# A change to a kernel

A Trainium2 kernel in raw Bass. Each change is traced through the code before it is run; then its result is given, and at the end why.

## The inputs

From the reference program:

~~~python
D_MODEL = 1024
BATCH = 1
SEQ = 128
DEPTH = 1
DEC_BATCH = 1
DEC_SEQ = 512
PAST_LEN = 128
F32 = jnp.float32
GRID_W = 64
EPS = 1e-6
FNET_W = 256
FNET_GROUPS = 4
LRU_W = 256
LRU_BLOCKS = 4
LRU_CONV = 4
LRU_C = 8.0
SC_W = 256
SC_CONV = 3
MLA_HEADS = 8
Q_LORA = 384
KV_LORA = 256
NOPE = 64
ROPE = 32
V_DIM = 64
QK_DIM = NOPE + ROPE
MLA_OUT = MLA_HEADS * V_DIM
N_FREQ = ROPE // 4
ROPE_BASE = 10000.0
ATTN_SCALE = QK_DIM ** -0.5
Q_BLOCK = 128
N_BRANCH = 4
IN_WIDTHS = (FNET_W, LRU_W, LRU_W, SC_W, SC_W, SC_W, Q_LORA, KV_LORA, ROPE)
D_IN = FNET_W + 2 * LRU_W + 3 * SC_W + Q_LORA + KV_LORA + ROPE
N_GROUPS = 4
EXP_PER_GROUP = 8
N_EXPERTS = N_GROUPS * EXP_PER_GROUP
TOP_K = 2
D_EXPERT = 256
kernel_name = 'hybrid_diffusion_prefix_trunk_step'
~~~

The reference program's inputs, by name, type and shape:

~~~text
x_prompt: float32 [1, 128, 1024]
x_sample: float32 [1, 512, 1024]
cache_ckv: float32 [1, 1, 128, 256]
cache_krope: float32 [1, 1, 128, 32]
state_rglru: float32 [1, 1, 2, 256]
c: float32 [1, 1024]
c_ctx: float32 [1024]
norm1_g: float32 [1, 1024]
norm2_g: float32 [1, 1024]
w_ada: float32 [1, 1024, 6144]
b_ada: float32 [1, 6144]
w_in: float32 [1, 1024, 2208]
lru_conv: float32 [1, 4, 256]
lru_wa: float32 [1, 2, 4, 64, 64]
lru_ba: float32 [1, 2, 256]
lru_wx: float32 [1, 2, 4, 64, 64]
lru_bx: float32 [1, 2, 256]
lru_lam: float32 [1, 2, 256]
sc_conv: float32 [1, 3, 256]
g_qa: float32 [1, 384]
w_qb: float32 [1, 384, 8, 96]
g_kva: float32 [1, 256]
w_kvb: float32 [1, 256, 8, 128]
g_qn: float32 [1, 96]
g_kn: float32 [1, 96]
w_pf: float32 [1, 256, 1024]
w_pl: float32 [1, 256, 1024]
w_ps: float32 [1, 256, 1024]
w_pm: float32 [1, 512, 1024]
w_gate: float32 [1, 1024, 4096]
w_out: float32 [1, 1024, 1024]
w_gr: float32 [1, 1024, 4]
b_gr: float32 [1, 4]
w_er: float32 [1, 1024, 32]
b_er: float32 [1, 32]
w1: float32 [1, 32, 1024, 256]
w3: float32 [1, 32, 1024, 256]
w2: float32 [1, 32, 256, 1024]
~~~

## The kernel

This version passes the check below. Parts that the changes do not touch are left out, as marked.

~~~python
from contextlib import ExitStack
import numpy as np
import concourse.bass as bass
from concourse import mybir
P = 128
D = 1024
KD = D // P
NLAT = 512
NCTX = 128
NT = NLAT + NCTX
TT = NT // P
LT = NLAT // P
# ... lines 13 to 21 left out
QKV = QL + KVL + ROPE
# ... lines 23 to 27 left out
NG, NE8, NE = 4, 8, 32
FE = 256
C = 80
NX = (2 * NT - 1) // C
CHUNKS = NE + NX
SLOTS = CHUNKS * C
LOGITS = NG + NE
# ... lines 35 to 43 left out
EW = KD * 2 * FE + 2 * D
# ... lines 45 to 62 left out
TINY, NTINY = columns([("ss1", TT), ("ss2", TT), ("ssq", 2 * TT), ("sskr", KT), ("rs", 16), ("mhalf", 10),
                       ("sp4", 4), ("nsp4", 4), ("lm", 4), ("lr", 4), ("ls", 4), ("lp", 4), ("lq", 4), ("hb", 8),
                       ("fin", 4), ("gcol", 1), ("mx", 2), ("nmx", 2), ("rsum", 2), ("rinv", 2), ("wt", 2 * TT),
                       ("pause", 4)])
# ... lines 67 to 83 left out
RING_USES += ["win0", "ada4", "win1", "ada5", "win2", "ada6", "dft", "ada7", "qkvA", "qkvB"]
RING_USES += [f"ada{i}" for i in range(8, ADA_CHUNKS)] + ["wkv", "wq"]
RING_USES += [f"gate{i}" for i in range(KD)] + ["woutA", "woutB"]
# ... lines 87 to 92 stand in the diff
    with ctx:
        def sb(name, n, dt=F32):
            return ctx.enter_context(nc.sbuf_tensor(name, [P, n], dt))
        def sem(name):
            return ctx.enter_context(nc.semaphore(name))
        def view(t, at, *shape):
            v = t[:, at:at + int(np.prod(shape))]
            if len(shape) == 1:
                return v
            names = "abcd"[:len(shape)]
            return v.rearrange(f"p ({' '.join(names)}) -> p {' '.join(names)}",
                               **{x: s for x, s in zip(names[1:], shape[1:])})
# ... lines 105 to 114 stand in the diff
        r_a = sb("r_a", H * KEYS)
        xtok = view(r_a, 0, TT, D)
        kT = view(r_a, 0, H, KEYS)
        r_b = sb("r_b", KD * NT)
        adarow = view(r_b, 0, 4 * D)
        qT = view(r_b, 0, H, NT)
        merged = view(r_b, 0, KD, NT)
        h2T = view(r_b, 0, KD, NT)
        y_sb = view(r_b, 0, 2, D)
        xgT = view(r_b, 2 * D, 2, KD, C)
# ... lines 125 to 134 left out
        wexp = [r_a[:, 0:EW], r_c[:, 0:EW]]
# ... lines 136 to 138 left out
        hT = view(r_t, 0, 2, 2, C)
        gate_e = view(r_t, 4 * C, 2, 2, C)
        sqbuf = sb("sqbuf", H * QK)
        r_v = sb("r_v", 5 * QKV)
# ... lines 143 to 148 stand in the diff
        ckvT = view(sb("r_ckv", 2 * KEYS), 0, 2, KEYS)
        r_d = sb("r_d", 4 * NT)
        af = view(r_d, 0, TT, 512)
# ... lines 152 to 157 left out
        r_s = sb("r_s", 4 * D)
# ... lines 159 to 163 left out
        acc = view(r_v, 0, NT)
        gtmp = sqbuf[:, 0:NT]
        g1_row, a2_row, b2_row, g2_row = (view(r_y, 0, 2, D), view(r_s, 0, 2, D), view(r_s, 2 * D, 2, D),
                                          view(r_d, 0, 2, D))
        lruw = view(sb("lruw", 8 * P), 0, 8, P)
        w_r = view(sb("w_r", KD * LOGITS), 0, KD, LOGITS)
# ... lines 170 to 179 left out
        ones = sb("ones", P)
        ints = sb("ints", 3 * TT + NX + 1 + CHUNKS + 3, I32)
        slots = ints[:, 0:2 * TT]
        tok_id = ints[:, 2 * TT:3 * TT]
        xinfo = ints[:, 3 * TT:3 * TT + NX + 1]
        tok0 = 3 * TT + NX + 1
        chunk_tok = ints[:, tok0:tok0 + CHUNKS]
        now_tok = [ints[:, tok0 + CHUNKS + i:tok0 + CHUNKS + i + 1] for i in range(2)]
        xtok_id = ints[:, tok0 + CHUNKS + 2:tok0 + CHUNKS + 3]
        R = {}
        at = 0
        for n, w in (("lg", TT * LOGITS), ("e4", TT * NG), ("q4", TT * NG), ("og", TT * NG), ("mul", TT * NE),
                     ("ein", TT * NE8), ("q8", TT * NE8), ("o1", TT * NE8), ("o2", TT * NE8), ("m1", TT * NE),
                     ("m2", TT * NE), ("msum", TT * NE), ("pre", TT * NE), ("t3", TT * NE), ("gmax", TT),
                     ("gw", TT), ("mm", TT), ("v1", TT), ("v2", TT), ("ed", TT), ("sl", TT), ("n", NE), ("ovn", NE),
                     ("incl", NE), ("db", NE), ("one", NE), ("cmp", NX * NE), ("xe", NX)):
            R[n] = (at, at + w)
            at += w
        assert at <= 5 * QKV
        def r(name):
            return r_v[:, R[name][0]:R[name][1]]
        def r3(name, n):
            return r(name).rearrange("p (t n) -> p t n", n=n)
# ... lines 203 to 208 left out
        def tiny(name, i=0, n=None):
            lo, hi = TINY[name]
            return tinys[:, lo + i:(lo + i + n) if n else hi]
        def spread(ap, axis, n):
            v = ap.unsqueeze(axis)
            shape = list(v.shape)
            shape[axis] = n
            return v.broadcast_to(shape)
        ident, tri = const("ident"), const("tri")
        ssq = tiny("ssq").rearrange("p (t k) -> p t k", k=2)
        rs = tiny("rs").rearrange("p (b h) -> p b h", b=2)
        rows_d = nc.dram_tensor("rows_scratch", [8, D], F32, kind="Internal").ap()
        h2_d = nc.dram_tensor("h2_scratch", [NT, D], F32, kind="Internal").ap()
        table_d = nc.dram_tensor("table_scratch", [SLOTS, 1], I32, kind="Internal").ap()
        y_d = nc.dram_tensor("y_scratch", [SLOTS, D], F32, kind="Internal").ap()
# ... lines 224 to 274 left out
        s_mdone = sem("merged_ready")
        s_wo = sem("wout_filled")
        s_x1 = sem("x1_ready")
        s_sq2 = sem("x1_squares")
        s_r2 = sem("rstd2_ready")
        s_h2 = sem("h2_ready")
        s_h2d = sem("h2_stored")
        s_ht = sem("h2T_filled")
        s_htd = sem("h2T_ready")
        s_lg = sem("logits_filled")
        s_ract = sem("router_exp")
        s_rexp = sem("router_exp_in")
        s_part = sem("router_parts")
        s_onehot = sem("onehot_ready")
        s_pre = sem("prefix_filled")
        s_slot = sem("slots_ready")
        s_yzero = sem("y_zeroed")
# ... lines 292 to 302 left out
        s_e1 = sem("expert_gated")
        s_hT = sem("hidden_ready")
        s_Y = sem("y_filled")
# ... lines 306 to 312 stand in the diff
        x_T, x_Td, x_A, x_th, x_g, x_h = (sem("x_filledT"), sem("x_readyT"), sem("x_hidden"), sem("x_tanh"),
                                          sem("x_gated"), sem("x_hiddenT"))
        x_Y, x_yd, x_st = sem("x_yfilled"), sem("x_ytaken"), sem("x_stored")
# ... lines 316 to 318 left out
            def step(ins):
                n[0] += 1
                ins.then_inc(s, 1)
                eng.wait_ge(s, n[0])
            return step
        def take(eng, name):
            eng.wait_ge(filled, filled_count(name))
            return psum[:, JOB[name] % 4, :]
# ... lines 327 to 331 left out
        def ring_wait(eng, name):
            n = USE[name]
            eng.wait_ge(ring_loaded[n % 2], 16 * (n // 2 + 1))
            return wring[n % 2]
        block = ctx.enter_context(nc.Block())
        @block.sync
        def _(sp):
# ... lines 339 to 391 left out
            sp.dma_start(out["krope"], kr_tok[:, LT, :]).then_inc(s_out, 16)
# ... lines 393 to 396 left out
            for s in range(2):
                sp.dma_start(wexp[s][:, 0:W13], a["w_e"][s, :, 0:W13]).then_inc(w13_loaded[s], 16)
                sp.dma_start(wexp[s][:, W13:EW], a["w_e"][s, :, W13:EW]).then_inc(w2_loaded[s], 16)
            with sp.Fori(2, KD - 1, 2) as m:
# ... lines 401 to 403 left out
            for i in range(2):
                sp.wait_ge(s_R, 4 * (KD - 1 + i))
                n = USE["woutA"] + i
# ... lines 407 to 409 left out
            load("xres", x1, x_dram)
            for i, (n, dst) in enumerate((("g1r", g1_row), ("a2r", a2_row), ("b2r", b2_row), ("g2r", g2_row))):
# ... lines 412 to 418 stand in the diff
                .then_inc(s_tab[0], 16)
            sp.dma_start(chunk_tok[0:C, 2:CHUNKS], table_d.rearrange("(c p) a -> p (c a)", p=C)[:, 2:CHUNKS],
                         allow_slow_non_contiguous=True) \
                .then_inc(s_tab[1], 16)
            def store_y(c, s):
                sp.wait_ge(s_ya, c + (s + 3))
                sp.wait_ge(s_yd, c + (s + 3))
                sp.dma_start(y_d.rearrange("(c p) d -> c p d", p=C)[bass.ds(c + s, 1), :, :]
                             .rearrange("a p d -> (a p) d"), y_sb[0:C, s, :]).then_inc(y_stored[s], 16)
            def expert_part(e, s, lo, hi, done):
                sp.dma_start(wexp[s][:, lo:hi], a["w_e"][bass.ds(e, 1), :, lo:hi].rearrange("a p n -> (a p) n")) \
# ... lines 430 to 437 left out
            with sp.Fori(0, NE - 5, 2) as c:
# ... lines 439 to 446 left out
            store_y(NE - 4, 1)
            for s in range(2):
# ... lines 449 to 466 stand in the diff
            sp.wait_ge(s_out, 16 * (3 + TT))
        @block.tensor
        def _(pe):
            mm, flip = nc.tensor.matmul, nc.tensor.transpose
            def begin(name):
# ... lines 472 to 474 left out
                return psum[:, n % 4, :]
            def both(o, w, x, **flags):
                mm(o[:, 0:NLAT], w, x[:, 0:NLAT], **flags)
                return mm(o[:, NLAT:NT], w, x[:, NLAT:NT], **flags)
            def modulation(ch):
                w = ring_wait(pe, f"ada{ch}").rearrange("p (k n) -> p k n", k=KD)
                o = begin(f"ar{ch}")
                for k in range(KD):
                    ins = mm(o[0:2, 0:512], scond[:, k, :], w[:, k, :], start=(k == 0), stop=(k == KD - 1))
                ins.then_inc(filled, 1)
            def modulation_T(name, first, last):
                o = begin(name)
                wait_drained(pe, *[f"ar{ch}" for ch in range(first, last)])
                for m in range(4 * (last - first)):
                    ins = flip(o[:, 2 * m:2 * m + 2], adarow[0:2, m * P:(m + 1) * P], ident[0:2, 0:2])
# ... lines 490 to 501 left out
            def wide_z(name):
                i = Z_NAMES.index(name)
                w = ring_wait(pe, f"win{i // 4}").rearrange("p (j k n) -> p j k n", j=4, k=KD)
# ... lines 505 to 538 left out
            w = ring_wait(pe, "dft").rearrange("p (t s n) -> p t s n", t=LT, s=2)
# ... lines 540 to 550 left out
            def qkv(t):
                o = begin(f"qkv{t}")
                for k in range(KD):
                    w = ring_wait(pe, "qkvA" if k < 4 else "qkvB")[:, (k % 4) * QKV:(k % 4 + 1) * QKV]
# ... lines 555 to 575 left out
            flip(o[0:8 * KD, 0:P], rowsrc.rearrange("p i k -> p (i k)"), ident).then_inc(filled, 1)
            def keys_values(t):
# ... lines 578 to 581 left out
                w = ring_wait(pe, "wkv")[:, 0:2 * D].rearrange("p (k n) -> p k n", k=2)
# ... lines 583 to 587 left out
            def queries(t):
                o = begin(f"q{t}")
                w = ring_wait(pe, "wq")[:, 0:3 * H * QK].rearrange("p (k n) -> p k n", k=3)
# ... lines 591 to 626 left out
            for i, (h, t) in enumerate(UNITS):
# ... lines 628 to 639 left out
                for j, kt in enumerate(keys):
                    ins = mm(psum[:, 3, (i % 2) * 512:(i % 2) * 512 + VD], probT[:, i % 2, j * P:(j + 1) * P],
# ... lines 642 to 644 left out
            for p in range(4):
                for t in range(TT):
                    ins = flip(psum[:, p, t * P:(t + 1) * P], o_tok[:, t, p * P:(p + 1) * P], ident)
# ... lines 648 to 652 left out
            with pe.Fori(0, KD - 1, 2) as m:
                for s in range(2):
# ... lines 655 to 657 left out
                    for b, (lo, hi) in enumerate(BRANCH):
                        og, ob = psum[:, (2 * b) % 4, :], psum[:, (2 * b + 1) % 4, :]
                        pe.wait_ge(s_gth, m * 4 + (4 * s + b + 1))
                        for k in range(KD):
                            ins = both(og, w[:, b, k, :], h1T[:, k, :], start=(k == 0), stop=(k == KD - 1))
                        ins.then_inc(s_G, 1)
                        pe.wait_ge(s_mrg, m * 4 + (4 * s + b + 1))
# ... lines 665 to 703 stand in the diff
                    for k in range(KD):
                        ins = mm(psum[:, 1, s * 512 + f * C:s * 512 + (f + 1) * C], wv[:, k, f * P:(f + 1) * P], xgT[:, s, k, :],
                                 start=(k == 0), stop=(k == KD - 1))
                return ins
            def project(w, s, y):
                w2 = w[:, W13:EW].rearrange("p (k n) -> p k n", k=2)
                for k in range(2):
                    for n in range(2):
                        ins = mm(y[0:C, n * 512:(n + 1) * 512], hT[:, s, k, :], w2[:, k, n * 512:(n + 1) * 512],
                                 start=(k == 0), stop=(k == 1))
                return ins
            def chunk_T(s):
                for k in range(KD):
                    ins = flip(psum[:, 0, k * P:k * P + C], xg[0:C, s, k * P:(k + 1) * P], ident[0:C, 0:C])
                return ins
            def first_product(c, s):
                pe.wait_ge(w13_loaded[1 - s], c * 8 + 16 * (s + 1))
                pe.wait_ge(s_xTd, c + (s + 2))
                hidden(wexp[1 - s], 1 - s).then_inc(s_A, 1)
            def last_product(c, s):
# ... lines 724 to 727 left out
                project(wexp[s], s, psum[:, 2 + s, :]).then_inc(s_Y, 1)
            pe.wait_ge(s_slot, 2)
            pe.wait_ge(xg_loaded[0], 16)
            chunk_T(0).then_inc(s_xT, 1)
            pe.wait_ge(w13_loaded[0], 16)
            pe.wait_ge(s_xTd, 1)
            hidden(wexp[0], 0).then_inc(s_A, 1)
            pe.wait_ge(xg_loaded[1], 16)
            chunk_T(1).then_inc(s_xT, 1)
            with pe.Fori(0, NE - 3, 2) as c:
                for s in range(2):
                    first_product(c, s)
                    pe.wait_ge(xg_loaded[s], c * 8 + 32)
                    chunk_T(s).then_inc(s_xT, 1)
                    last_product(c, s)
            first_product(NE - 2, 0)
            last_product(NE - 2, 0)
            last_product(NE - 2, 1)
            pe.wait_ge(s_ya, NE + 2)
# ... lines 747 to 761 stand in the diff
            A = nc.scalar.activation
            act.wait_ge(loaded["cond"], 16)
            A(scond, cond, ACT.Tanh, scale=0.5).then_inc(s_aact, 1)
            act.wait_ge(s_lam, 1)
            A(tiny("lr"), tiny("lm"), ACT.Exp, scale=-1.0).then_inc(s_aact, 1)
            act.wait_ge(loaded["x"], 16)
            for t in range(TT):
                if t:
                    act.wait_ge(s_sq1, t)
                A(sqx, xtok[:, t, :], ACT.Square, scale=D ** -0.5, accum_out=tiny("ss1", t, 1)).then_inc(s_sq1, 1)
            def take_rows(ch):
                A(adarow[0:2, ch % 4 * 512 + 2048 * (ch >= 8):ch % 4 * 512 + 2048 * (ch >= 8) + 512],
                  take(act, f"ar{ch}")[0:2, 0:512], ACT.Copy).then_inc(drain(f"ar{ch}"), 1)
# ... lines 775 to 777 left out
            for k in range(0, KD, 2):
                o = take(act, f"xt{k}")
                A(h1T[:, k, 0:NLAT], o[:, 0:NLAT], ACT.Identity, bias=ada[:, k, 0:1], scale=mod1[:, k, 0:1])
                A(h1T[:, k, NLAT:NT], o[:, NLAT:NT], ACT.Identity, bias=ada[:, k, 1:2],
                  scale=mod1[:, k, 1:2]).then_inc(drain(f"xt{k}"), 1)
            def copy_z(n):
                o = take(act, n)
                kind, j = n[:-1], int(n[-1])
                if kind == "xl":
                    A(xl_pad[:, j, XLAT:XLAT + NLAT], o[:, 0:NLAT], ACT.Copy)
                    A(xl_pad[:, j, XCTX:XCTX + NCTX], o[:, NLAT:NT], ACT.Copy).then_inc(drain(n), 1)
# ... lines 789 to 793 left out
            def lru_act(n):
# ... lines 795 to 806 left out
                A(lt[:, 3, :], lt[:, 2, :], ACT.Square).then_inc(s_lact, 1)
            def lru_root(n):
                act.wait_ge(s_ldve, 3 * n + 1)
                A(lt[:, 3, :], lt[:, 3, :], ACT.Sqrt, scale=0.25).then_inc(s_lact, 1)
# ... lines 811 to 821 left out
            for j in range(2):
                act.wait_ge(s_gpoly, j + 1)
                A(yf[:, j, :], yf[:, j, :], ACT.Tanh, scale=GELU_C).then_inc(s_gtanh, 1)
# ... lines 825 to 842 left out
            def keys_act(t):
# ... lines 844 to 846 left out
                A(sqbuf[:, 0:H * NOPE], o[:, 0:H * NOPE], ACT.Square).then_inc(s_kss, 1)
                A(v_sb[:, t, :], o[:, 512:1024], ACT.Copy).then_inc(drain(f"vk{t}"), 1)
# ... lines 849 to 852 left out
            def queries_act(t):
                o = take(act, f"q{t}")
                act.wait_ge(s_krs, KT + t)
                A(sqbuf[:, :], o[:, 0:H * QK], ACT.Square).then_inc(s_kss, 1)
# ... lines 857 to 867 left out
            def exps(i):
# ... lines 869 to 873 left out
                A(prob[:, i % 2, 0:w], psum[:, i % 2, 0:w], ACT.Exp, bias=tiny("nmx", i % 2, 1), scale=ATTN_SCALE,
# ... lines 875 to 877 left out
            for i in range(len(UNITS)):
                if i % 2:
                    w = NT if UNITS[i][1] < LT else P
# ... lines 881 to 883 left out
                    A(probT[:, 1, 0:w], psum[:, 2, 0:w], ACT.Copy).then_inc(s_pT, 1)
                if i + 2 < len(UNITS):
                    exps(i + 2)
            for p in (0, 2):
                act.wait_ge(s_oT, p + 1)
                A(oT[:, p, :], psum[:, p, 0:NT], ACT.Copy).then_inc(s_oTd, 1)
            act.sem_inc(s_gth, 2)
            with act.Fori(0, KD - 1, 2) as m:
                for g in range(8):
# ... lines 893 to 908 stand in the diff
            A(r("ed"), r("ed"), ACT.Exp).then_inc(s_ract, 1)
            act.wait_ge(s_slot, 2)
            act.sem_inc(s_ya, 2)
            def take_T(s, done):
                A(xgT[:, s, :, :], psum[:, 0, :].rearrange("p (k n) -> p k n", k=KD)[:, :, 0:C], ACT.Copy) \
                    .then_inc(done, 1)
            def tanh_a(s, done):
                A(gate_e[:, s], psum[:, 1, s * 512:s * 512 + 2 * C].rearrange("p (f n) -> p f n", f=2), ACT.Tanh,
                  scale=0.5).then_inc(done, 1)
            def take_y_left(c, s):
                act.wait_ge(s_Y, c + (s + 1))
                act.wait_ge(y_stored[s], c * 8 + 16)
                A(y_sb[0:C, s, 0:512], psum[0:C, 2 + s, 0:512], ACT.Copy).then_inc(s_ya, 1)
            act.wait_ge(s_xT, 1)
            take_T(0, s_xTd)
            act.wait_ge(s_A, 1)
            tanh_a(0, s_eth)
            act.wait_ge(s_xT, 2)
            take_T(1, s_xTd)
            with act.Fori(0, NE - 3, 2) as c:
                for s in range(2):
                    act.wait_ge(s_A, c + (s + 2))
                    tanh_a(1 - s, s_eth)
                    act.wait_ge(s_xT, c + (s + 3))
                    take_T(s, s_xTd)
                    take_y_left(c, s)
            act.wait_ge(s_A, NE)
            tanh_a(1, s_eth)
            for s in range(2):
                take_y_left(NE - 2, s)
# ... lines 939 to 952 stand in the diff
            step = stepper(dve, dve_step)
            v.memset(ones[:, :], 1.0).then_inc(s_set, 1)
# ... lines 955 to 1073 left out
            dve.wait_ge(s_yzero, 16)
# ... lines 1075 to 1166 left out
            for i, (h, t) in enumerate(UNITS):
                if i % 2 == 0:
# ... lines 1169 to 1172 left out
                    v.tensor_copy(probT[:, 0, 0:w], psum[:, 2, 0:w]).then_inc(s_pT, 1)
# ... lines 1174 to 1180 left out
            for p in (1, 3):
                dve.wait_ge(s_oT, p + 1)
                v.tensor_copy(oT[:, p, :], psum[:, p, 0:NT]).then_inc(s_oTd, 1)
            dve.sem_inc(s_mrg, 2)
            with dve.Fori(0, KD - 1, 2) as m:
                for g in range(8):
# ... lines 1187 to 1189 left out
                    v.scalar_tensor_tensor(out=acc if b == 0 else gtmp, in0=gth[:, g % 2, :], scalar=1.0,
                                           in1=psum[:, (2 * g + 1) % 4, 0:NT], op0=ALU.add, op1=ALU.mult) \
# ... lines 1192 to 1198 left out
                    else:
                        v.tensor_tensor(merged[:, bass.ds(m + s, 1), :].rearrange("p a n -> p (a n)"), acc, gtmp,
# ... lines 1201 to 1204 left out
            def residual(t):
                k = 0 if t < LT else 1
                dve.wait_ge(s_wo, t + 1)
                if t:
                    dve.wait_ge(s_x1, t)
                step(v.tensor_tensor(wide2, psum[:, t % 2, :], g1_row[:, k, :], ALU.mult))
                v.tensor_tensor(x1[:, t, :], x1[:, t, :], wide2, ALU.add).then_inc(s_x1, 1)
# ... lines 1212 to 1232 stand in the diff
                step(v.tensor_tensor(eq, eq, spread(const(rev), 1, TT), ALU.mult))
                step(v.tensor_reduce(r("mm"), eq, AX.X, ALU.max))
                step(v.tensor_tensor(hot, eq, spread(r("mm"), 2, n), ALU.is_equal))
            step(v.tensor_reduce(r("gmax"), lg[:, :, 0:NG], AX.X, ALU.max))
            v.tensor_tensor(r3("e4", NG), lg[:, :, 0:NG], spread(r("gmax"), 2, NG), ALU.subtract).then_inc(s_rexp, 1)
            first_of_max(lg[:, :, 0:NG], NG, r("gmax"), r3("q4", NG), r3("og", NG), "rev4")
            dve.wait_ge(s_ract, 1)
            step(v.tensor_reduce(r("gw"), r3("e4", NG), AX.X, ALU.add))
            step(v.reciprocal(r("gw"), r("gw")))
            for g in range(NG):
                v.tensor_tensor(r3("mul", NE)[:, :, g * NE8:(g + 1) * NE8], lg[:, :, NG + g * NE8:NG + (g + 1) * NE8],
                                spread(r3("og", NG)[:, :, g], 2, NE8), ALU.mult).then_inc(s_part, 1)
            dve.wait_ge(s_part, NG)
            step(v.tensor_tensor(r3("ein", NE8), r3("mul", NE)[:, :, 0:NE8], r3("mul", NE)[:, :, NE8:2 * NE8],
                                 ALU.add))
            for g in range(2, NG):
                step(v.tensor_tensor(r3("ein", NE8), r3("ein", NE8), r3("mul", NE)[:, :, g * NE8:(g + 1) * NE8],
                                     ALU.add))
            step(v.tensor_reduce(r("v1"), r3("ein", NE8), AX.X, ALU.max))
            first_of_max(r3("ein", NE8), NE8, r("v1"), r3("q8", NE8), r3("o1", NE8), "rev8")
            step(v.scalar_tensor_tensor(out=r("ein"), in0=r("o1"), scalar=-BIG, in1=r("ein"), op0=ALU.mult,
                                        op1=ALU.add))
            step(v.tensor_reduce(r("v2"), r3("ein", NE8), AX.X, ALU.max))
            first_of_max(r3("ein", NE8), NE8, r("v2"), r3("q8", NE8), r3("o2", NE8), "rev8")
            v.tensor_tensor(r("ed"), r("v2"), r("v1"), ALU.subtract).then_inc(s_rexp, 1)
            for g in range(NG):
                gg = spread(r3("og", NG)[:, :, g], 2, NE8)
                v.tensor_tensor(r3("m1", NE)[:, :, g * NE8:(g + 1) * NE8], r3("o1", NE8), gg, ALU.mult)
                v.tensor_tensor(r3("m2", NE)[:, :, g * NE8:(g + 1) * NE8], r3("o2", NE8), gg, ALU.mult) \
                    .then_inc(s_part, 1)
            dve.wait_ge(s_part, 2 * NG)
            v.tensor_tensor(r("msum"), r("m1"), r("m2"), ALU.add).then_inc(s_onehot, 1)
            dve.wait_ge(s_ract, 2)
            step(v.tensor_scalar(r("v1"), r("ed"), 1.0, None, ALU.add))
            step(v.reciprocal(r("v1"), r("v1")))
            step(v.tensor_tensor(tiny("wt", 0, TT), r("v1"), r("gw"), ALU.mult))
            step(v.tensor_tensor(tiny("wt", TT, TT), tiny("wt", 0, TT), r("ed"), ALU.mult))
            v.memset(r("one"), 1.0)
            dve.wait_ge(s_pre, 1)
            step(v.tensor_copy(r("pre"), psum[:, 1, 0:TT * NE]))
            step(v.tensor_copy(r("n"), psum[:, 1, TT * NE:(TT + 1) * NE]))
            step(v.tensor_scalar(r("ovn"), r("n"), float(C), None, ALU.is_gt))
            for j in range(2, (NT - 1) // C + 1):
                step(v.scalar_tensor_tensor(out=r("ovn"), in0=r("n"), scalar=float(j * C), in1=r("ovn"),
# ... lines 1277 to 1279 left out
            step(v.tensor_scalar(r("db"), r("db"), float(C), float((NE - 1) * C), ALU.mult, ALU.add))
            step(v.tensor_tensor(r("db"), r("db"), const("ebase"), ALU.subtract))
            step(v.tensor_scalar(r("t3"), r("pre"), float(C), None, ALU.is_ge))
            step(v.tensor_tensor(r3("t3", NE), r3("t3", NE), spread(r("db"), 1, TT), ALU.mult))
            step(v.tensor_tensor(r("t3"), r("t3"), r("pre"), ALU.add))
            step(v.tensor_tensor(r3("t3", NE), r3("t3", NE), spread(const("ebase"), 1, TT), ALU.add))
            for i, m in enumerate(("m1", "m2")):
                step(v.tensor_tensor(r("mul"), r("t3"), r(m), ALU.mult))
                step(v.tensor_reduce(r("sl"), r3("mul", NE), AX.X, ALU.add))
                step(v.tensor_copy(slots[:, i * TT:(i + 1) * TT], r("sl")))
            v.tensor_copy(tok_id[:, :], const("tok")).then_inc(s_slot, 1)
            step(v.tensor_tensor(r3("cmp", NE), spread(r("incl"), 1, NX),
                                 spread(const("xio"), 2, NE), ALU.is_le))
            step(v.tensor_reduce(r("xe"), r3("cmp", NE), AX.X, ALU.add))
            step(v.tensor_scalar(r("xe"), r("xe"), float(NE - 1), None, ALU.min))
            step(v.tensor_copy(xinfo[:, 0:NX], r("xe")))
            v.tensor_copy(xinfo[:, NX:NX + 1], r("incl")[:, NE - 1:NE]).then_inc(s_slot, 1)
            def gate(tanh, n_t, gated, n_g, hs, done):
                dve.wait_ge(tanh, n_t)
                a_, u_ = (psum[:, 1, hs * 512 + i * 2 * C:hs * 512 + (i + 1) * 2 * C]
                          .rearrange("p (f n) -> p f n", f=2) for i in range(2))
                v.scalar_tensor_tensor(out=gate_e[:, hs], in0=gate_e[:, hs], scalar=1.0, in1=a_, op0=ALU.add, op1=ALU.mult) \
                    .then_inc(gated, 1)
                dve.wait_ge(gated, n_g)
                v.tensor_tensor(hT[:, hs, :, :], gate_e[:, hs], u_, ALU.mult).then_inc(done, 1)
            dve.sem_inc(s_yd, 2)
            def take_y_right(c, s):
                dve.wait_ge(s_Y, c + (s + 1))
                dve.wait_ge(y_stored[s], c * 8 + 16)
                v.tensor_copy(y_sb[0:C, s, 512:1024], psum[0:C, 2 + s, 512:1024]).then_inc(s_yd, 1)
            gate(s_eth, 1, s_e1, 1, 0, s_hT)
            with dve.Fori(0, NE - 3, 2) as c:
                for s in range(2):
                    gate(s_eth, c + (s + 2), s_e1, c + (s + 2), 1 - s, s_hT)
                    take_y_right(c, s)
            gate(s_eth, NE, s_e1, NE, 1, s_hT)
# ... lines 1316 to 1329 stand in the diff
                v.tensor_tensor(x1[:, t, :], x1[:, t, :], yab[:, b, 1, :], ALU.add).then_inc(s_fo, 1)
        @block.gpsimd
        def _(pool):
# ... lines 1333 to 1338 left out
            def pause(i):
                g.tensor_tensor(tiny("pause", i, 1), tiny("mhalf", 0, 1), tiny("mhalf", 0, 1), ALU.mult)
            step(g.memset(chunk_tok[:, :], 0))
            pool.dma_start(table_d.rearrange("(c p) a -> p (c a)", p=C), chunk_tok[0:C, :],
# ... lines 1343 to 1346 left out
            step(g.memset(r_d[0:C, 0:D], 0.0))
            pool.wait_ge(s_mod1, 1)
            pool.dma_start(y_d[NE * C:SLOTS, :].rearrange("(x p) d -> p x d", p=C), spread(r_d[0:C, 0:D], 1, NX)) \
                .then_inc(s_yzero, 16)
# ... lines 1351 to 1376 left out
            rotate(halves, halves, cos, sin, None,
                   lambda x: x[:, 0:LT * HALF].rearrange("p (t n) -> p t n", n=HALF)).then_inc(s_krr, 1)
# ... lines 1379 to 1381 left out
            for t in range(TT):
# ... lines 1383 to 1388 left out
                if t < LT:
# ... lines 1390 to 1394 left out
            for t in range(TT):
                pool.wait_ge(s_sq2, t + 1)
                rstd(tiny("ss2", t, 1), 1, s_r2)
            pool.wait_ge(s_tset, 16)
            pool.wait_ge(s_slot, 1)
            for i in range(2):
                for t in range(TT):
                    pool.indirect_dma_start(table_d, bass.IndirectOffsetOnAxis(ap=slots[:, i * TT + t:i * TT + t + 1],
                                                                              axis=0),
                                            tok_id[:, t:t + 1], None).then_inc(s_scat, 16)
            def gather(dst, idx, done):
                pool.indirect_dma_start(dst, None, h2_d, bass.IndirectOffsetOnAxis(ap=idx, axis=0)).then_inc(done, 16)
            pool.wait_ge(s_h2d, 16 * TT)
            pool.wait_ge(s_tab[0], 16)
            for c in range(2):
                gather(xg[0:C, c, :], chunk_tok[0:C, c:c + 1], xg_loaded[c])
            pool.wait_ge(s_tab[1], 16)
            def step_in_loop(ins, n, s):
                ins.then_inc(s_now, 1)
                pool.wait_ge(s_now, n)
                pause(s)
            with pool.Fori(2, NE - 1, 2) as c:
                for s in range(2):
                    pool.wait_ge(s_xT, c + (s - 1))
                    step_in_loop(g.tensor_copy(now_tok[s][0:C, :], chunk_tok[0:C, bass.ds(c + s, 1)]), c + (s - 1),
                                 s)
# ... lines 1421 to 1441 stand in the diff
        w.reshape(k, P, -1, n).transpose(2, 1, 0, 3).reshape(-1, P, k * n)
def _columns_of(v):
    return v.reshape(-1, P).T
def _constants():
    t = np.arange(NLAT)
    inv = 10000.0 ** (-np.arange(HALF // 2) / (HALF // 2))
    ang = np.concatenate([(t // GRID_W)[:, None] * inv, (t % GRID_W)[:, None] * inv], axis=1)
    ang = ang.reshape(LT, P, HALF).transpose(1, 0, 2).reshape(P, -1)
# ... lines 1450 to 1453 left out
    one = np.ones((P, 1))
    parts = {
        "ident": np.eye(P), "tri": np.triu(np.ones((P, P)), 1), "cos": np.cos(ang), "sin": np.sin(ang),
        "rev4": one * np.arange(NG, 0, -1), "rev8": one * np.arange(NE8, 0, -1), "ebase": one * np.arange(NE) * C,
        "xio": one * np.arange(NX), "tok": np.arange(NT).reshape(TT, P).T,
        "cs64": np.concatenate([np.kron(two, np.cos(c64)), np.kron(two, np.sin(c64))], axis=1),
        "dftc": np.concatenate([np.cos(dc), -np.sin(dc)], axis=1) / np.sqrt(NCTX * 64.0),
    }
    consts = np.concatenate([parts[k] for k in CONST], axis=1).astype(np.float32)
    dl = 2 * np.pi * (np.outer(t, t) % NLAT) / NLAT
    dft = np.stack([np.cos(dl), -np.sin(dl)], axis=1) / np.sqrt(NLAT * 64.0)
    dft = dft.reshape(LT, P, 2 * NLAT).transpose(1, 0, 2).reshape(P, -1).astype(np.float32)
    return consts, dft
def kernel(x_prompt, x_sample, cache_ckv, cache_krope, state_rglru, c, c_ctx,
# ... lines 1468 to 1494 left out
    gate = f(w_gate)[0].reshape(KD, P, 4, KD, P)
# ... lines 1496 to 1507 left out
        "w_r": _tiles(cat([f(w_gr)[0], f(w_er)[0]], axis=1), None),
# ... lines 1509 to 1520 left out
    ins, given = {}, {}
# ... lines 1522 to 1524 left out
        ins[name] = nc.dram_tensor(f"in_{name}", list(v.shape), F32, kind="ExternalInput").ap()
# ... lines 1526 to 1532 left out
~~~

## The check

Each version is built for the chip and then run in the instruction-level simulator with its race detector on. The run must end, and the outputs must be finite and agree with the reference within bounds. A version can fail by a data race, a semaphore race, a deadlock, NaN or inf, wrong values, a read of memory that it has not written, or a refusal by the build. The simulator fills memory that was never written with NaN and refuses most reads of bytes that still belong to an earlier tile.

## Change 1, to the kernel above

~~~diff
--- before.py
+++ after.py
@@ -87,6 +87,8 @@
 USE = {n: i for i, n in enumerate(RING_USES)}
 GATE0 = USE["gate0"]
 UNITS = [(h, t) for h in range(H) for t in range(TT)]
+H2_EARLY = 3
+YAB = 4
 BRANCH = [(0, 2), (2, 4), (4, 6), (6, 10)]
 def build(nc, a, out):
     ctx = ExitStack()
@@ -105,10 +107,9 @@
         psum = ctx.enter_context(nc.psum_tensor("psum", [P, 4, 1024], F32))
         r_w = sb("r_w", 2 * RING)
         wring = [r_w[:, 0:RING], r_w[:, RING:2 * RING]]
-        h2 = view(r_w, 0, TT, D)
+        h2_late = view(r_w, 0, TT - H2_EARLY, D)
         xg = view(r_w, TT * D, 2, D)
-        wide = view(r_w, (TT + 2) * D, D)
-        yab = view(r_w, 0, 2, 2, D)
+        yab = view(r_w, 0, YAB, 2, D)
         r_h = sb("r_h", KD * NT)
         h1T = view(r_h, 0, KD, NT)
         x1 = view(r_h, 0, TT, D)
@@ -143,6 +144,8 @@
         sqx = view(r_v, 0, D)
         qkv_tok = view(r_v, 0, TT, QKV)
         v_sb = view(r_v, 0, KT, H * VD)
+        h2_early = view(r_v, 0, H2_EARLY, D)
+        h2 = [h2_early[:, t, :] for t in range(H2_EARLY)] + [h2_late[:, t, :] for t in range(TT - H2_EARLY)]
         kr_tok = view(sb("r_kr", KT * ROPE), 0, KT, ROPE)
         kr_rot = view(sb("r_krr", KT * ROPE), 0, KT, ROPE)
         rot = view(sb("r_rot", 4 * P), 0, 4, P)
@@ -306,7 +309,8 @@
         s_ya = sem("y_half_act")
         s_yd = sem("y_half_dve")
         y_stored = [sem(f"y_stored{i}") for i in range(2)]
-        yab_loaded = [sem(f"yab_loaded{i}") for i in range(2)]
+        yab_loaded = [sem(f"yab_loaded{i}") for i in range(YAB)]
+        s_yw = sem("first_weighted")
         s_fo = sem("final_ready")
         s_out = sem("outputs_stored")
         x_idx, x_w, x_in = sem("x_index"), sem("x_weights"), sem("x_tokens")
@@ -412,7 +416,7 @@
                 load(n, dst, rows_d[2 * i:2 * i + 2, :].partition_broadcast(P))
             for t in range(TT):
                 sp.wait_ge(s_h2, t + 1)
-                sp.dma_start(h2_d[t * P:(t + 1) * P, :], h2[:, t, :]).then_inc(s_h2d, 16)
+                sp.dma_start(h2_d[t * P:(t + 1) * P, :], h2[t]).then_inc(s_h2d, 16)
             sp.wait_ge(s_scat, 16 * 2 * TT)
             sp.dma_start(chunk_tok[0:C, 0:2], table_d.rearrange("(c p) a -> p (c a)", p=C)[:, 0:2],
                          allow_slow_non_contiguous=True) \
@@ -449,18 +453,19 @@
                 store_y(NE - 2, s)
             sp.wait_ge(s_slot, 2)
             n_x = sp.value_load(xinfo[0:1, NX:NX + 1], min_val=0, max_val=NX)
-            with sp.Fori(0, NX) as x:
-                with sp.If(x < n_x):
-                    sp.wait_ge(x_st, (x + 1) * 16)
-                    sp.wait_ge(s_yzero, 16)
-                    e = sp.value_load(xinfo[0:1, bass.ds(x, 1)], min_val=0, max_val=NE - 1)
-                    sp.dma_start(wexp[0], a["w_e"][bass.ds(e, 1), :, :].rearrange("a p n -> (a p) n")) \
-                        .then_inc(x_w, 16)
-                    sp.dma_start(xtok_id[0:C, :], table_d.rearrange("(c p) a -> c p a", p=C)
-                                 [bass.ds(x + NE, 1), :, :].rearrange("a p b -> (a p) b")).then_inc(x_idx, 16)
-                    sp.wait_ge(x_yd, x + 1)
-                    sp.dma_start(y_d.rearrange("(c p) d -> c p d", p=C)[bass.ds(x + NE, 1), :, :]
-                                 .rearrange("a p d -> (a p) d"), y_sb[0:C, 0, :]).then_inc(x_st, 16)
+            with sp.If(n_x > 0):
+                with sp.Fori(0, NX) as x:
+                    with sp.If(x < n_x):
+                        sp.wait_ge(x_st, (x + 1) * 16)
+                        sp.wait_ge(s_yzero, 16)
+                        e = sp.value_load(xinfo[0:1, bass.ds(x, 1)], min_val=0, max_val=NE - 1)
+                        sp.dma_start(wexp[0], a["w_e"][bass.ds(e, 1), :, :].rearrange("a p n -> (a p) n")) \
+                            .then_inc(x_w, 16)
+                        sp.dma_start(xtok_id[0:C, :], table_d.rearrange("(c p) a -> c p a", p=C)
+                                     [bass.ds(x + NE, 1), :, :].rearrange("a p b -> (a p) b")).then_inc(x_idx, 16)
+                        sp.wait_ge(x_yd, x + 1)
+                        sp.dma_start(y_d.rearrange("(c p) d -> c p d", p=C)[bass.ds(x + NE, 1), :, :]
+                                     .rearrange("a p d -> (a p) d"), y_sb[0:C, 0, :]).then_inc(x_st, 16)
             for t in range(TT):
                 sp.wait_ge(s_fo, t + 1)
                 sp.dma_start(out["y"][t * P:(t + 1) * P, :], x1[:, t, :]).then_inc(s_out, 16)
@@ -665,39 +670,58 @@
                         for kk in range(lo, hi):
                             ins = both(ob, wb[:, s, kk, :], inputs[kk], start=(kk == lo), stop=(kk == hi - 1))
                         ins.then_inc(s_R, 1)
-            wo = [ring_wait(pe, "woutA"), ring_wait(pe, "woutB")]
+            def output_half(t, half):
+                w = ring_wait(pe, "woutA" if half == 0 else "woutB")
+                for k in range(4 * half, 4 * half + 4):
+                    for n in range(2):
+                        ins = mm(psum[:, t % 2, n * 512:(n + 1) * 512], merged[:, k, t * P:(t + 1) * P],
+                                 w[:, (k % 4) * D + n * 512:(k % 4) * D + (n + 1) * 512],
+                                 start=(k == 0), stop=(k == KD - 1))
+                return ins
+            def output(t):
+                pe.wait_ge(s_x1, t - 1)
+                output_half(t, 0)
+                output_half(t, 1).then_inc(s_wo, 1)
+            def h2_T(t):
+                pe.wait_ge(s_h2, t + 1)
+                if t:
+                    pe.wait_ge(s_htd, t)
+                for k in range(KD):
+                    ins = flip(psum[:, 3, k * P:(k + 1) * P], h2[t][:, k * P:(k + 1) * P], ident)
+                ins.then_inc(s_ht, 1)
+            def logits(t):
+                pe.wait_ge(s_htd, t + 1)
+                for k in range(KD):
+                    ins = mm(psum[:, 2, t * LOGITS:(t + 1) * LOGITS], h2T[:, k, t * P:(t + 1) * P], w_r[:, k, :],
+                             start=(k == 0), stop=(k == KD - 1))
+                return ins
             pe.wait_ge(s_mdone, KD)
             pe.wait_ge(s_gth, 4 * KD + 2)
-            for t in range(TT):
-                if t >= 2:
-                    pe.wait_ge(s_x1, t - 1)
-                for k in range(KD):
-                    for n in range(2):
-                        ins = mm(psum[:, t % 2, n * 512:(n + 1) * 512], merged[:, k, t * P:(t + 1) * P],
-                                 wo[k // 4][:, (k % 4) * D + n * 512:(k % 4) * D + (n + 1) * 512],
-                                 start=(k == 0), stop=(k == KD - 1))
-                ins.then_inc(s_wo, 1)
-            for t in range(TT):
-                pe.wait_ge(s_h2, t + 1)
-                if t >= 2:
-                    pe.wait_ge(s_htd, t - 1)
-                for k in range(KD):
-                    ins = flip(psum[:, 2 + t % 2, k * P:(k + 1) * P], h2[:, t, k * P:(k + 1) * P], ident)
-                ins.then_inc(s_ht, 1)
-            pe.wait_ge(s_htd, TT)
             pe.wait_ge(loaded["wr"], 16)
-            for t in range(TT):
-                for k in range(KD):
-                    ins = mm(psum[:, 0, t * LOGITS:(t + 1) * LOGITS], h2T[:, k, t * P:(t + 1) * P], w_r[:, k, :],
-                             start=(k == 0), stop=(k == KD - 1))
-            ins.then_inc(s_lg, 1)
+            for half in range(2):
+                for t in range(2):
+                    ins = output_half(t, half)
+                    if half:
+                        ins.then_inc(s_wo, 1)
+            output(2)
+            h2_T(0)
+            output(3)
+            logits(0)
+            h2_T(1)
+            output(4)
+            logits(1)
+            h2_T(2)
+            for t in range(2, TT - 1):
+                logits(t)
+                h2_T(t + 1)
+            logits(TT - 1).then_inc(s_lg, 1)
             pe.wait_ge(s_onehot, 1)
-            msum = r3("msum", NE)
-            for t in range(TT + 1):
-                for u in range(min(t + 1, TT)):
-                    ins = mm(psum[:, 1, t * NE:(t + 1) * NE], tri if u == t else ones[:, :], msum[:, u, :],
-                             start=(u == 0), stop=(u == min(t, TT - 1)))
-            ins.then_inc(s_pre, 1)
+            msum = r("msum")
+            for back in range(1, TT + 1):
+                mm(psum[:, 1, back * NE:(TT + 1) * NE], ones[:, :], msum[:, 0:(TT + 1 - back) * NE],
+                   start=(back == 1), stop=(back == TT))
+            mm(psum[:, 1, 0:NE], tri, msum[:, 0:NE], start=True, stop=True)
+            mm(psum[:, 1, NE:TT * NE], tri, msum[:, NE:TT * NE], start=False, stop=True).then_inc(s_pre, 1)
             def hidden(w, s):
                 wv = w[:, 0:W13].rearrange("p (k n) -> p k n", k=KD)
                 for f in range(4):
@@ -747,15 +771,16 @@
             pe.wait_ge(s_yd, NE + 2)
             pe.wait_ge(s_xTd, NE)
             n_x = pe.value_load(xinfo[0:1, NX:NX + 1], min_val=0, max_val=NX)
-            with pe.Fori(0, NX) as x:
-                with pe.If(x < n_x):
-                    pe.wait_ge(x_in, (x + 1) * 16)
-                    chunk_T(0).then_inc(x_T, 1)
-                    pe.wait_ge(x_Td, x + 1)
-                    pe.wait_ge(x_w, (x + 1) * 16)
-                    hidden(wexp[0], 0).then_inc(x_A, 1)
-                    pe.wait_ge(x_h, x + 1)
-                    project(wexp[0], 0, psum[:, 2, :]).then_inc(x_Y, 1)
+            with pe.If(n_x > 0):
+                with pe.Fori(0, NX) as x:
+                    with pe.If(x < n_x):
+                        pe.wait_ge(x_in, (x + 1) * 16)
+                        chunk_T(0).then_inc(x_T, 1)
+                        pe.wait_ge(x_Td, x + 1)
+                        pe.wait_ge(x_w, (x + 1) * 16)
+                        hidden(wexp[0], 0).then_inc(x_A, 1)
+                        pe.wait_ge(x_h, x + 1)
+                        project(wexp[0], 0, psum[:, 2, :]).then_inc(x_Y, 1)
         @block.scalar
         def _(act):
             step = stepper(act, act_step)
@@ -893,16 +918,23 @@
                     act.wait_ge(s_G, m * 4 + (g + 1))
                     act.wait_ge(s_mrg, m * 4 + (g + 1))
                     A(gth[:, g % 2, :], psum[:, (2 * g) % 4, 0:NT], ACT.Tanh, scale=0.5).then_inc(s_gth, 1)
-            for t in range(TT):
+            def squares(t):
                 act.wait_ge(s_x1, t + 1)
                 if t:
                     act.wait_ge(s_sq2, t)
                 A(view(r_t, 0, D), x1[:, t, :], ACT.Square, scale=D ** -0.5,
                   accum_out=tiny("ss2", t, 1)).then_inc(s_sq2, 1)
-            for t in range(TT):
+            def take_h2T(t):
                 act.wait_ge(s_ht, t + 1)
-                A(h2T[:, :, t * P:(t + 1) * P], psum[:, 2 + t % 2, :].rearrange("p (k n) -> p k n", k=KD), ACT.Copy) \
+                A(h2T[:, :, t * P:(t + 1) * P], psum[:, 3, :].rearrange("p (k n) -> p k n", k=KD), ACT.Copy) \
                     .then_inc(s_htd, 1)
+            squares(0)
+            squares(1)
+            for t in range(2, TT):
+                squares(t)
+                take_h2T(t - 2)
+            take_h2T(TT - 2)
+            take_h2T(TT - 1)
             act.wait_ge(s_rexp, 1)
             A(r("e4"), r("e4"), ACT.Exp).then_inc(s_ract, 1)
             act.wait_ge(s_rexp, 2)
@@ -939,14 +971,18 @@
             for s in range(2):
                 act.wait_ge(y_stored[s], 8 * NE + 16)
             n_x = act.value_load(xinfo[0:1, NX:NX + 1], min_val=0, max_val=NX)
-            with act.Fori(0, NX) as x:
-                with act.If(x < n_x):
-                    act.wait_ge(x_T, x + 1)
-                    take_T(0, x_Td)
-                    act.wait_ge(x_A, x + 1)
-                    tanh_a(0, x_th)
-                    act.wait_ge(x_Y, x + 1)
-                    A(y_sb[0:C, 0, :], psum[0:C, 2, :], ACT.Copy).then_inc(x_yd, 1)
+            with act.If(n_x > 0):
+                with act.Fori(0, NX) as x:
+                    with act.If(x < n_x):
+                        act.wait_ge(x_T, x + 1)
+                        take_T(0, x_Td)
+                        act.wait_ge(x_A, x + 1)
+                        tanh_a(0, x_th)
+                        act.wait_ge(x_Y, x + 1)
+                        A(y_sb[0:C, 0, :], psum[0:C, 2, :], ACT.Copy).then_inc(x_yd, 1)
+            for t in range(TT):
+                act.wait_ge(yab_loaded[t % YAB], 32 * (t // YAB + 1))
+                A(yab[:, t % YAB, 0, :], yab[:, t % YAB, 0, :], ACT.Copy, scale=tiny("wt", t, 1)).then_inc(s_yw, 1)
         @block.vector
         def _(dve):
             v = nc.vector
@@ -1212,21 +1248,22 @@
             def modulated(t):
                 k = 0 if t < LT else 1
                 dve.wait_ge(s_r2, t + 1)
-                step(v.scalar_tensor_tensor(out=h2[:, t, :], in0=x1[:, t, :], scalar=tiny("ss2", t, 1),
+                step(v.scalar_tensor_tensor(out=h2[t], in0=x1[:, t, :], scalar=tiny("ss2", t, 1),
                                             in1=a2_row[:, k, :], op0=ALU.mult, op1=ALU.mult))
-                v.tensor_tensor(h2[:, t, :], h2[:, t, :], b2_row[:, k, :], ALU.add).then_inc(s_h2, 1)
+                v.tensor_tensor(h2[t], h2[t], b2_row[:, k, :], ALU.add).then_inc(s_h2, 1)
             wide2 = view(r_y, 2 * D, D)
-            for t in range(TT):
-                residual(t)
+            residual(0)
             dve.wait_ge(loaded["a2r"], 16)
             dve.wait_ge(loaded["b2r"], 16)
-            dve.wait_ge(s_wo, TT)
-            for t in range(TT):
-                modulated(t)
+            for t in range(1, TT):
+                residual(t)
+                modulated(t - 1)
+            modulated(TT - 1)
             lg = r3("lg", LOGITS)
             dve.wait_ge(s_lg, 1)
             dve.wait_ge(loaded["rows"], 16)
-            step(v.tensor_tensor(lg, psum[:, 0, 0:TT * LOGITS].rearrange("p (t n) -> p t n", n=LOGITS),
+            dve.wait_ge(s_h2d, 16 * H2_EARLY)
+            step(v.tensor_tensor(lg, psum[:, 2, 0:TT * LOGITS].rearrange("p (t n) -> p t n", n=LOGITS),
                                  spread(row("br"), 1, TT), ALU.add))
             def first_of_max(x, n, m, eq, hot, rev):
                 step(v.tensor_tensor(eq, x, spread(m, 2, n), ALU.is_equal))
@@ -1316,14 +1353,15 @@
             for s in range(2):
                 take_y_right(NE - 2, s)
             n_x = dve.value_load(xinfo[0:1, NX:NX + 1], min_val=0, max_val=NX)
-            with dve.Fori(0, NX) as x:
-                with dve.If(x < n_x):
-                    gate(x_th, x + 1, x_g, x + 1, 0, x_h)
+            with dve.If(n_x > 0):
+                with dve.Fori(0, NX) as x:
+                    with dve.If(x < n_x):
+                        gate(x_th, x + 1, x_g, x + 1, 0, x_h)
             dve.wait_ge(loaded["g2r"], 16)
             for t in range(TT):
-                b, k = t % 2, (0 if t < LT else 1)
-                dve.wait_ge(yab_loaded[b], 32 * (t // 2 + 1))
-                step(v.tensor_scalar(yab[:, b, 0, :], yab[:, b, 0, :], tiny("wt", t, 1), None, ALU.mult))
+                b, k = t % YAB, (0 if t < LT else 1)
+                dve.wait_ge(yab_loaded[b], 32 * (t // YAB + 1))
+                dve.wait_ge(s_yw, t + 1)
                 step(v.scalar_tensor_tensor(out=yab[:, b, 1, :], in0=yab[:, b, 1, :], scalar=tiny("wt", TT + t, 1),
                                             in1=yab[:, b, 0, :], op0=ALU.mult, op1=ALU.add))
                 step(v.tensor_tensor(yab[:, b, 1, :], yab[:, b, 1, :], g2_row[:, k, :], ALU.mult))
@@ -1421,21 +1459,22 @@
                     gather(xg[0:C, s, :], now_tok[s][0:C, :], xg_loaded[s])
             pool.wait_ge(s_xT, NE)
             n_x = pool.value_load(xinfo[0:1, NX:NX + 1], min_val=0, max_val=NX)
-            with pool.Fori(0, NX) as x:
-                with pool.If(x < n_x):
-                    pool.wait_ge(x_idx, (x + 1) * 16)
-                    pause(2)
-                    gather(xg[0:C, 0, :], xtok_id[0:C, :], x_in)
+            with pool.If(n_x > 0):
+                with pool.Fori(0, NX) as x:
+                    with pool.If(x < n_x):
+                        pool.wait_ge(x_idx, (x + 1) * 16)
+                        pause(2)
+                        gather(xg[0:C, 0, :], xtok_id[0:C, :], x_in)
             for s in range(2):
                 pool.wait_ge(y_stored[s], 8 * NE + 16)
             pool.wait_ge(x_st, n_x * 16 + 16)
             pause(3)
             for t in range(TT):
-                if t >= 2:
-                    pool.wait_ge(s_fo, t - 1)
+                if t >= YAB:
+                    pool.wait_ge(s_fo, t - YAB + 1)
                 for i in range(2):
-                    pool.indirect_dma_start(yab[:, t % 2, i, :], None, y_d, bass.IndirectOffsetOnAxis(
-                        ap=slots[:, i * TT + t:i * TT + t + 1], axis=0)).then_inc(yab_loaded[t % 2], 16)
+                    pool.indirect_dma_start(yab[:, t % YAB, i, :], None, y_d, bass.IndirectOffsetOnAxis(
+                        ap=slots[:, i * TT + t:i * TT + t + 1], axis=0)).then_inc(yab_loaded[t % YAB], 16)
 def _tiles(w, n):
     k = w.shape[0] // P
     return w.reshape(k, P, -1).transpose(1, 0, 2).reshape(P, -1) if n is None else \
~~~

### Trace

1. Hunks in order.
- Constants `H2_EARLY = 3`, `YAB = 4`.
- `h2` splits: tiles 0 to 2 move to `r_v`, tiles 3 and 4 stay in `r_w`. `wide` goes, and `yab` grows to 4 pairs.
- `yab_loaded` grows to 4 semaphores; `s_yw` is new.
- SP stores `h2[t]`; its extra-chunk loop goes under `If(n_x > 0)`, as on the other engines.
- PE: output products, transposes and logits interleave; transposes use `psum[:, 3]`, logits `psum[:, 2]`; the prefix sum is rebuilt in `psum[:, 1]`.
- ACT: `squares` and `take_h2T` interleave; ACT scales the first gathered row.
- DVE: `residual` and `modulated` interleave; new wait `s_h2d >= 16 * H2_EARLY`; logits read from `psum[:, 2]`; the final loop waits `s_yw`.
- Pool: the final gathers run four deep.

2. Sizes. NT = 640, so TT = 5. QKV = 384 + 256 + 32 = 672, and `r_v` has 3360 columns; `h2_early` takes 3072. `yab` takes 4·2·1024 = 8192 columns of `r_w`. The old `wide` ended at (5+2+1)·1024 = 8192, so `yab` ends where a passing view ended.

3. Can the new PE order deadlock? PE issues output 0 and 1, then `output(2)` waits `s_x1 >= 1`, given by `residual(0)` after `s_wo >= 1`. `h2_T(0)` waits `s_h2 >= 1`: DVE runs residual 0, residual 1, modulated 0, needing `s_wo >= 2` and `s_r2 >= 1`, and `squares(0)` feeds Pool. `logits(0)` waits `s_htd >= 1`: ACT runs `squares(2)` first, needing `s_x1 >= 3`, hence output 2, already issued. `logits(1)` needs `squares(3)`, hence output 3, issued. `logits(2)` needs `squares(4)`, hence `residual(4)` and output 4, also issued. The tail has only t = 3 and 4, whose squares are done. No cycle. The load of `wr` is in lines left out.

4. Does `h2T` overwrite `merged`, both at `r_b` column 0 in the same layout? `take_h2T(0)` writes token columns 0 to 127 for every k, read only by output 0. `h2_T(0)` follows `output(2)` on PE, and `s_ht` follows that. For t = 1 and 2 the transposes follow outputs 3 and 4. For t = 3 and 4 all outputs are past. Columns never cross.

5. Does `h2_late` overwrite a `wout` ring slot still in use? `modulated(3)` is DVE's first writer there, after `residual(4)` waited `s_wo >= 5`, so every output product is complete. `h2_early` replaces `acc`; `residual(0)` waited `s_wo >= 1`, which PE gives only after `s_mdone` reached KD. Both close.

6. PSUM reuse. `psum[:, t % 2]` is rewritten by output t after `s_x1 >= t - 1`, and the residual's PSUM read is stepped before that increment. `psum[:, 3]` is rewritten by `h2_T(t)` after `s_htd >= t`. Logits groups in `psum[:, 2]` use 36 columns each and finish one before another starts. The two halves n = 0, 1 of an output occupy different 2 KiB banks, so their starts do not disturb each other.

7. When may the router overwrite `h2_early`? DVE writes `lg` at the beginning of `r_v`, after `dve.wait_ge(s_lg, 1)` and `dve.wait_ge(s_h2d, 16 * H2_EARLY)`. `s_lg` orders the transposes' reads. The SP stores read the same bytes: `sp.dma_start(h2_d[...], h2[t]).then_inc(s_h2d, 16)` for t = 0 to 4. The total is 80; the wait is 48. Question: can stores 3 and 4 supply part of the 48? Each issue is gated only by `sp.wait_ge(s_h2, t + 1)`, and no store waits for the previous one. `s_lg` implies `s_h2` reached 5, so all five can be in flight at this wait. Increments of stores 0, 3 and 4 can help make 48 while stores 1 and 2 still read `r_v`.

8. Does the shared SP queue order them? The Trainium skill's DMA page says completion is not FIFO per issuing engine, and warns that two DMAs in flight on one semaphore can meet a lower wait with increments from the later one. So 48 does not mean the first three stores finished. Different increments can meet this wait, and behind it the write of `lg` (180 columns from column 0, inside h2 tile 0) is not ordered after the store of tile 0. The earlier full wait `pool.wait_ge(s_h2d, 16 * TT)` had no such ambiguity, because 80 needs all five. This suspicion stands.

9. The prefix sum. The ones-products for back = 1 to 5 write columns back·32 to 191 of `psum[:, 1]`; back = 1 starts, the rest add. At block t (t = 1 to 5) this totals all earlier blocks; column block 5 holds the counts. Then `mm(psum[:, 1, 0:NE], tri, ..., start=True, stop=True)` writes columns 0 to 31 of the same bank. Next, `mm(psum[:, 1, NE:TT * NE], tri, ..., start=False, stop=True)` is meant to add to columns 32 to 159.

10. Does it add? By the Trainium skill's PSUM page, a start clears the written-bits of the whole 2 KiB bank in the quadrants written, not just of its own columns. All 128 partitions are written, and columns 0 to 191 lie in one bank. The bits of columns 32 to 159 are therefore clear, and the last product overwrites them. Tiles 1 to 4 lose the totals of earlier tiles. Columns 160 to 191 keep their data, so `n` stays right, but tokens of different tiles receive the same `slots`. On the chip the scatter into `table_d` then collides, and wrong rows are gathered: finite, wrong values. This is a second fault.

11. The final stage. `yab[2, 1]` and `yab[3, 0]` overlap `xg` (columns 5D to 7D). Pool waits for both `y_stored` at 8·32 + 16 and for `x_st` before gathering, and a stored chunk has been transposed from `xg`. For t = 4, slot 0: Pool waits `s_fo >= 1`, given after DVE finished with slot 0; ACT and DVE wait 64, which needs all four gathers of that slot. ACT's scaled row reaches DVE through `s_yw >= t + 1`. `wt` was written before DVE raised `s_slot`, which ACT waited on. SBUF operands and a [P,1] scale are legal on ACT.

12. The `If(n_x > 0)` wrapper encloses whole loops on five engines with the same value, so either all enter or none do. Pool's `x_st` wait of n_x·16 + 16 is unchanged. Nothing fails here.

13. Weighing. Two faults stand. The `s_h2d` wait comes first in execution, before the router, and its ambiguity exists whatever order the simulator happens to pick. The prefix fault would show only later. The forecast is a semaphore race at `dve.wait_ge(s_h2d, 16 * H2_EARLY)`.

Verdict before the run: it fails with a semaphore race (chance of passing: 6 in 100).

### Result

The version failed with a semaphore race.

~~~text
SemaphoreRace: DVE (I-4155) waits for semaphore $174 h2_stored >= 48, which can be met by SP (I-170) (incremented it to 16), SP (I-172) (incremented it to 32), SP (I-174) (incremented it to 48) and also by SP (I-174) (incremented it to 48), SP (I-176) (incremented it to 64), SP (I-178) (incremented it to 80): on hardware the wait may pass after either.
~~~

## Why change 1 failed

Another version passed the same check. Against the failing version (the hunks that bear on the fault; 4 others are left out):

~~~diff
--- before.py
+++ after.py
@@ -281,7 +281,7 @@
         s_sq2 = sem("x1_squares")
         s_r2 = sem("rstd2_ready")
         s_h2 = sem("h2_ready")
-        s_h2d = sem("h2_stored")
+        s_h2d = [sem("h2_early_stored"), sem("h2_late_stored")]
         s_ht = sem("h2T_filled")
         s_htd = sem("h2T_ready")
         s_lg = sem("logits_filled")
@@ -416,7 +416,7 @@
                 load(n, dst, rows_d[2 * i:2 * i + 2, :].partition_broadcast(P))
             for t in range(TT):
                 sp.wait_ge(s_h2, t + 1)
-                sp.dma_start(h2_d[t * P:(t + 1) * P, :], h2[t]).then_inc(s_h2d, 16)
+                sp.dma_start(h2_d[t * P:(t + 1) * P, :], h2[t]).then_inc(s_h2d[t >= H2_EARLY], 16)
             sp.wait_ge(s_scat, 16 * 2 * TT)
             sp.dma_start(chunk_tok[0:C, 0:2], table_d.rearrange("(c p) a -> p (c a)", p=C)[:, 0:2],
                          allow_slow_non_contiguous=True) \
@@ -1262,7 +1261,8 @@
             lg = r3("lg", LOGITS)
             dve.wait_ge(s_lg, 1)
             dve.wait_ge(loaded["rows"], 16)
-            dve.wait_ge(s_h2d, 16 * H2_EARLY)
+            dve.wait_ge(s_h2d[0], 16 * H2_EARLY)
+            step(v.memset(r("msum"), 0.0))
             step(v.tensor_tensor(lg, psum[:, 2, 0:TT * LOGITS].rearrange("p (t n) -> p t n", n=LOGITS),
                                  spread(row("br"), 1, TT), ALU.add))
             def first_of_max(x, n, m, eq, hot, rev):
@@ -1442,7 +1443,8 @@
                                             tok_id[:, t:t + 1], None).then_inc(s_scat, 16)
             def gather(dst, idx, done):
                 pool.indirect_dma_start(dst, None, h2_d, bass.IndirectOffsetOnAxis(ap=idx, axis=0)).then_inc(done, 16)
-            pool.wait_ge(s_h2d, 16 * TT)
+            pool.wait_ge(s_h2d[0], 16 * H2_EARLY)
+            pool.wait_ge(s_h2d[1], 16 * (TT - H2_EARLY))
             pool.wait_ge(s_tab[0], 16)
             for c in range(2):
                 gather(xg[0:C, c, :], chunk_tok[0:C, c:c + 1], xg_loaded[c])
~~~

SP issues five stores with `sp.dma_start(h2_d[t * P:(t + 1) * P, :], h2[t]).then_inc(s_h2d, 16)`, so one semaphore climbs to 80. Each issue is held only by `s_h2`. DVE's added `dve.wait_ge(s_h2d, 16 * H2_EARLY)` asks for 48. It follows `s_lg`, so all five stores may have been issued. The message names the alternatives: I-170, I-172 and I-174, or I-174, I-176 and I-178. A store's increments come from several DMA engines and nothing orders those engines, so later stores' increments on some engines can fill the count while the early stores are still reading `h2_early` on others, and the next DVE write, `lg`, covers 180 columns of tile 0 in `r_v`.

The deciding rule is the message's: different increments can meet the wait, since those of the last two stores are ordered neither after the wait nor after the increments it counts. The Trainium skill's DMA page agrees: completion is not FIFO per issuing engine, and DMAs in flight on one semaphore can fill each other's count.

The repair cures it. The early stores get their own semaphore through `s_h2d[t >= H2_EARLY]`, and `dve.wait_ge(s_h2d[0], 16 * H2_EARLY)` then asks for that semaphore's whole total, 48. Pool waits for both totals, 48 and 32. In the kernel before the change `h2` lay in `r_w`, and the printed wait asked for all 80.

A chip can be harmed too: by the DMA page the pass does not prove the early reads finished, so `h2_d` could receive router values (not run).

The trace in hindsight. The forecast was right. Steps 7 and 8 decided it: five stores, total 80, wait 48, with later stores able to fill the count. The message settles that doubt with the last three stores; step 7's example was stores 0, 3 and 4. Step 10's second fault, the `start=True` on columns 0 to 31 clearing the bits of columns 32 to 159, follows from the Trainium skill's PSUM page but was not run. The printed hunks of the passing version do not show those products, so how it avoids that fault cannot be read here. Step 3 leans on left-out lines for the load of `wr` and Pool's `rstd`; step 12 does for the first `x_st` increment.

To carry over. When a change adds a wait for some of the DMAs that share a semaphore, count every DMA that can be in flight at that point; if the wait is below their total, a later DMA whose increment is ordered neither after the wait nor after the increments it counts can meet it, and the cure is then a wait for the total, a semaphore of its own for the awaited group, or such an order.
